# A change to a kernel

A Trainium2 kernel in Tile. Each change is traced through the code before it is run; then its result is given, and at the end why.

## The inputs

From the reference program:

~~~python
D_MODEL = 1024
BATCH = 1
SEQ = 512
DEPTH = 1
HEAD_DIM = 128
HEADS_PER_GROUP = 4
DILATION_GROUPS = ((128, 1), (512, 4), (2048, 16))
N_GROUPS = 3
ATT_WIDTH = HEADS_PER_GROUP * HEAD_DIM
QKV_WIDTH = N_GROUPS * ATT_WIDTH
BAND_BLOCK = 128
LRU_WIDTH = D_MODEL
LRU_BLOCKS = 16
LRU_BLOCK_DIM = LRU_WIDTH // LRU_BLOCKS
CONV_WIDTH = 4
LRU_C = 8.0
N_BRANCHES = 2
NORM_EPS = 1e-6
NEG_INF = -1e30
SPLIT_SIZES = (QKV_WIDTH, QKV_WIDTH, QKV_WIDTH, ATT_WIDTH, LRU_WIDTH, LRU_WIDTH, N_BRANCHES * D_MODEL)
IN_WIDTH = 3 * QKV_WIDTH + ATT_WIDTH + 2 * LRU_WIDTH + N_BRANCHES * D_MODEL
DEPTH_2 = 2
HEAD_DIM_2 = 64
GM_GROUPS = 4
GM_CHUNK = 128
GM_WIDTH = GM_GROUPS * HEAD_DIM_2
DA_HEADS = 4
DA_QK_DIM = HEAD_DIM_2 // 2
DA_V_DIM = HEAD_DIM_2
DA_QK_WIDTH = DA_HEADS * 2 * DA_QK_DIM
DA_WIDTH = DA_HEADS * DA_V_DIM
NSA_HEADS = 8
NSA_KV_GROUPS = 2
NSA_WIDTH = NSA_HEADS * HEAD_DIM_2
NSA_KV_WIDTH = NSA_KV_GROUPS * HEAD_DIM_2
CMP_LEN = 32
CMP_STRIDE = 16
SLC_LEN = 64
def setup_inputs(seed=0):
    out = dict(first_inputs(seed))
    for name, value in second_inputs(seed + 1).items():
        if name != "x":
            out[name + "_2"] = value
    return out
def setup_inputs(seed=0):
    import zlib
    import numpy as np
    out = dict(_drawn_inputs(seed))
    spreads = {}
    factors = {'b_mod': 4.075,
     'g_pre': 3.17,
     'conv_b': 6.705,
     'b_rg': 64.0,
     'b_ig': 52.069,
     'g_post': 3.913,
     'gm_ln_g_2': 8.0,
     'gm_b_s_2': 2.962,
     'da_lambda_2': 8.0,
     'da_sub_g_2': 6.299,
     'nsa_cmp_pe_2': 48.731}
    for name, (base, spread) in spreads.items():
        noise = np.random.default_rng([zlib.crc32(name.encode()), seed]).standard_normal(out[name].shape)
        drawn = base * np.exp(spread * noise) if base else spread * noise
        out[name] = __import__('jax').numpy.asarray(drawn.astype(out[name].dtype))
    for name, factor in factors.items():
        out[name] = (out[name] * factor).astype(out[name].dtype)
    return out
~~~

## The kernel

This version passes the check below. Parts that the changes do not touch are left out, as marked.

~~~python
import math
import numpy as np
import concourse.bass as bass
import concourse.tile as tile
from concourse import mybir
F32 = mybir.dt.float32
F32R = mybir.dt.float32r
AF = mybir.ActivationFunctionType
ALU = mybir.AluOpType
AX = mybir.AxisListType.X
S = 512
D = 1024
NT = 4
KD = 8
# ... lines 15 to 24 left out
NPC = _o
# ... lines 26 to 78 left out
class TagPool:
    def __init__(self, pool, bufs):
        self.pool, self.bufs = pool, bufs
    def tile(self, shape, dt, name, tag):
        return self.pool.tile(shape, dt, name=name, tag=tag, bufs=self.bufs[tag])
# ... lines 84 to 115 left out
        st, r = P.t(2), P.t(2)
        nc.vector.tensor_scalar(st, self.bc[hf][:, 0:2], 1.0 / D, EPS, op0=ALU.mult, op1=ALU.add)
        nc.gpsimd.tensor_tensor(r, st, P.mhalf.to_broadcast([128, 2]), op=ALU.pow)
# ... lines 119 to 124 left out
class NormMod(Norm):
    def __init__(self, P, xs, a, b):
# ... lines 127 to 129 left out
        self.keep, self.raw = False, []
    def step(self, c, hf):
        P, nc = self.P, self.P.nc
        hs = slice(hf * 256, (hf + 1) * 256)
        if hf == 0:
            self.hh.append(P.s(F32R))
            self.hl.append(P.s(F32R))
            if self.keep:
                self.raw.append(P.s())
        t = self.raw[c][:, hs] if self.keep else P.q()
        hi, lo = self.hh[c][:, hs], self.hl[c][:, hs]
# ... lines 141 to 152 left out
class Forms:
# ... lines 154 to 160 left out
    def sums(self):
# ... lines 162 to 166 left out
        self.t2, self.t3, self.t4 = ([[], []] for _ in range(3))
        four = [None, None]
        for k in range(4):
            t1, t2 = h.raw[k], h.raw[k + 4]
            b2 = b[:, k + 4:k + 5]
            x23 = [P.s(F32R) for _ in range(2)]
            if k % 2 == 0:
                four = [P.s(F32R) for _ in range(2)]
# ... lines 175 to 191 left out
    def over(self):
        P, h = self.P, self.h
        self.t1 = [[t[:, self.r] for t in a[0:4]] for a in (h.hh, h.hl)]
        for k in range(4):
            P.split(h.raw[k][:, self.l], self.t1[0][k], self.t1[1][k])
# ... lines 197 to 219 left out
        P, nc = self.P, self.P.nc
        hs = slice(hf * 256, (hf + 1) * 256)
        if hf == 0:
            t = P.q()
            nc.vector.scalar_tensor_tensor(t, self.xs[c][:, hs], P.col("final_g", c), self.bc[hf], op0=ALU.mult,
                                           op1=ALU.mult)
            nc.sync.dma_start(P.out[c * 128:(c + 1) * 128, hs], t)
            return
        t = self.scaled[c // 2]
        if c > 5:
            nc.vector.tensor_mul(t[:, c % 2], t[:, c % 2], self.bc[hf])
            nc.sync.dma_start(P.out[c * 128:(c + 1) * 128, hs], t[:, c % 2])
        elif c % 2:
            nc.vector.tensor_tensor(t, t, self.bc[hf][:, None, :].to_broadcast([128, 2, 256]), op=ALU.mult)
            nc.sync.dma_start(P.out[(c - 1) * 128:(c + 1) * 128, hs].rearrange("(a p) n -> p a n", a=2), t)
class Prog:
    def __init__(self, tc, A, out):
        self.tc, self.nc, self.A, self.out = tc, tc.nc, A, out
# ... lines 238 to 243 stand in the diff
        self.uid += 1
        return f"{p}{self.uid}"
    def s(self, dt=F32, shape=(128, 512)):
        return self.sp.tile(list(shape), dt, name=self.nm("s"), tag="s")
    def sm(self, shape=(128, 1280), dt=F32):
        return self.sp.tile(list(shape), dt, name=self.nm("sm"), tag="sm")
    def pT(self, shape=(128, 1280), dt=F32):
        return self.sp.tile(list(shape), dt, name=self.nm("pT"), tag="pT")
    def q(self, dt=F32, shape=(128, 256)):
        return self.sp.tile(list(shape), dt, name=self.nm("q"), tag="q")
    def t(self, n=8):
        return self.tp.tile([128, n], F32, name=self.nm("t"), tag="t")
    def acc(self):
        return self.pa.tile([128, 512], F32, name=self.nm("acc"), tag="acc")
    def att(self):
        return self.pt.tile([128, 512], F32, name=self.nm("att"), tag="att")
    def col(self, name, i=0, n=1):
        o = PC[name] + i
        return self.pc[:, o:o + n]
    def k(self, name, n, o=0):
        return self.cc[:, CC[name] + o:CC[name] + o + n]
    def evac(self, out, ps):
        self.flip ^= 1
        if self.flip:
# ... lines 268 to 284 stand in the diff
    def catch_up(self):
        for _ in range(3):
            if self.later:
                self.later.pop(0)()
    def pipeline(self, units, offs, dense=(), every=1, start=0, pin=()):
        dense = list(dense)
        for step in range(len(units) + max(offs)):
            if dense and step >= start and step % every == 0:
                f = dense.pop(0)
                if f:
                    f()
            for st, off in enumerate(offs):
                k = step - off
                if 0 <= k < len(units):
                    if step in pin:
                        with self.tc.issue_after(self.last_mm):
                            units[k][st]()
                    else:
                        units[k][st]()
        for f in dense:
            if f:
                f()
    def wload(self, pieces, kc, w):
        raw = self.wp.tile([128, kc, w], F32, name=self.nm("raw"), tag="raw")
        for c, ap in pieces:
            wd = ap.shape[1]
            self.nc.sync.dma_start(raw[:, :, c:c + wd], ap.rearrange("(k p) n -> p k n", p=128))
        return raw
# ... lines 313 to 322 left out
    def wsplit(self, src, shape):
        hi = self.wp.tile(shape, F32R, name=self.nm("hi"), tag="hi")
        lo = self.wp.tile(shape, F32R, name=self.nm("lo"), tag="lo")
# ... lines 326 to 331 left out
    def mm3(self, ps, hi, lo, xh, xl, kc):
        mm = self.nc.tensor.matmul
        for k in range(kc):
            mm(ps, hi[:, k, :], xh[k], start=(k == 0), stop=False)
        for k in range(kc):
            mm(ps, lo[:, k, :], xh[k], start=False, stop=False)
        for k in range(kc):
            self.last_mm = mm(ps, hi[:, k, :], xl[k], start=False, stop=(k == kc - 1)).ins
    def stepsF(self, pieces, w, kc, xh, xl, cb, view=None, att=()):
        st = {}
        def load():
            st["raw"] = self.wload(pieces, kc, w)
        def step(m):
            if not st:
                load()
            raw = st["raw"]
            src = raw[:, :, m * 128:(m + 1) * 128] if view is None else view(raw, m)
            hi, lo = self.wsplit(src, [128, kc, 128])
            ps = self.att() if m in att else self.acc()
# ... lines 351 to 357 stand in the diff
    def linF(self, *args, **kw):
        for f in self.stepsF(*args, **kw):
            f()
    def stepsT(self, pieces, w, xh, xl, cb, att=()):
        mm = self.nc.tensor.matmul
        st = {}
        def load():
            st["raw"] = self.wload(pieces, KD, w)
        def step(tb):
            if not st:
                load()
            if tb == 0:
                raw = st["raw"]
                st["ws"] = [self.wsplit(raw[:, 4 * a:4 * a + 4, :], [128, 4, w]) for a in range(2)]
            ws = st["ws"]
            ps = (self.att() if tb in [0] else self.acc())[:, 0:w]
            ts = slice(tb * 128, (tb + 1) * 128)
            for i, (x, part) in enumerate(((xh, 0), (xh, 1), (xl, 0))):
                for k in range(KD):
                    self.last_mm = mm(ps, x[k][:, ts], ws[k // 4][part][:, k % 4, :], start=(i == 0 and k == 0),
# ... lines 378 to 384 stand in the diff
    def linT(self, *args):
        for f in self.stepsT(*args):
            f()
    def head_loads(self, i):
        l, s = divmod(i, 3)
        if s == 1:
            w = self.A["w_in_2"][l]
            aps = w[:, 512:768], w[:, 768:1024]
        else:
            aps = self.A["ffn_w_gate_2"][l, s // 2][:, 0:256], self.A["ffn_w_up_2"][l, s // 2][:, 0:256]
        return [lambda ap=ap: self.wload([(0, ap)], KD, 256) for ap in aps]
    def head_prep(self, loads, alloc=None):
        self.pre = {}
        raws = {}
        def one(n):
            if n < 2:
                raws[n] = loads[n]()
            src = raws[n % 2][:, :, (n // 2) * 128:(n // 2 + 1) * 128]
# ... lines 403 to 405 left out
            else:
                parts = []
                for get in alloc[2 * n:2 * n + 2]:
                    w = 4 if get == self.s else KD
                    parts.append([get(shape=(128, w, 128), dt=F32R) for _ in range(KD // w)])
# ... lines 411 to 436 left out
    def head(self, cbs, xh, xl):
        self.head_half(1, xh, xl)
        for cb, (_, _, ps) in zip(cbs, self.done):
# ... lines 440 to 443 left out
    def tail(self, loads, xh, xl, upd, norm, steps=False, prep=None, wide={}, fill={}, early=0):
# ... lines 445 to 447 left out
        def operands(c, hf):
# ... lines 449 to 452 left out
            else:
                while len(ws) <= c // 2:
# ... lines 455 to 481 left out
        nxt = getattr(norm, "nxt", None)
# ... lines 483 to 531 left out
        if steps:
# ... lines 533 to 535 left out
    def mod_tasks(self, w_ap, cs, bias, dst):
        nc = self.nc
        st = {}
        def piece(k):
            def load(k):
                st[k] = self.ap_.tile([128, 1024], F32, name=self.nm("mraw"), tag="mraw")
                nc.sync.dma_start(st[k], w_ap[k * 128:(k + 1) * 128, :])
            def f():
                if k not in st:
                    load(k)
                if k == 0:
                    st["acc"] = self.ap_.tile([128, 1024], F32, name=self.nm("macc"), tag="macc")
                with self.tc.issue_after(self.last_mm):
                    if k == 0:
                        nc.vector.tensor_scalar(st["acc"], st[k], cs[:, 0:1], None, op0=ALU.mult)
                    else:
                        nc.vector.scalar_tensor_tensor(st["acc"], st[k], cs[:, k:k + 1], st["acc"],
                                                       op0=ALU.mult, op1=ALU.add)
            def ahead():
                if k not in st:
                    load(k)
            f.load = ahead
            return f
        def fin():
            acc = st["acc"]
            t = self.ap_.tile([128, 1024], F32, name=self.nm("mraw"), tag="mraw")
# ... lines 562 to 571 left out
    def half_tasks(self, l, i):
# ... lines 573 to 575 left out
        for h in range(2):
            st = {}
            def load(k, h=h, st=st):
                st[k] = self.s()
                o = i * D + h * 512
                nc.sync.dma_start(st[k], w[k * 128:(k + 1) * 128, o:o + 512])
            def piece(k, st=st, load=load):
                for n in range(k, min(k + 3, KD)):
                    if n not in st:
                        load(n)
# ... lines 586 to 588 left out
                        nc.vector.tensor_scalar(st["acc"], st[k], cs[:, 0:1], None, op0=ALU.mult)
                    else:
                        nc.vector.scalar_tensor_tensor(st["acc"], st[k], cs[:, k:k + 1], st["acc"], op0=ALU.mult,
                                                       op1=ALU.add)
# ... lines 593 to 596 left out
                        nc.tensor.matmul(ps[:, c:c + 1], st["acc"][:, c * 128:(c + 1) * 128], self.ones[:, 0:1],
                                         start=(c == 0), stop=(c == 3))
                nc.vector.tensor_tensor(dst[:, h * 4:h * 4 + 4], ps[:, 0:4], self.col("b_ada", l * 72 + i * 8 + h * 4, 4),
                                        op=ALU.add)
            out.append([lambda k=k, f=piece: f(k) for k in range(KD)] + [fin])
        return out
    def modcol(self, i):
        return self.mod[:, i * 8:(i + 1) * 8]
    def ada_tasks(self, l):
        out = []
        w = self.A["w_ada_2"][l]
        for i in range(9):
            out += self.mod_tasks(w[:, i * D:(i + 1) * D], self.cs[:, 8:16],
                                  self.col("b_ada", l * 72 + i * 8, 8), self.modcol(3 + 9 * l + i))
        return out
    def run(self):
        tc = self.tc
        with tc.tile_pool(name="cst", bufs=1) as self.cp, \
             tc.tile_pool(name="wts", bufs=1) as wp, \
             tc.tile_pool(name="ada", bufs=1) as ap_, \
             tc.tile_pool(name="tiny", bufs=24) as self.tp, \
             tc.tile_pool(name="work", bufs=1) as sp, \
# ... lines 619 to 627 stand in the diff
            for l in range(2):
                self.layer(l)
    def setup(self):
        nc, A, cp = self.nc, self.A, self.cp
        self.pc = cp.tile([128, NPC], F32, name="pc")
        nc.sync.dma_start(self.pc, A["pcol"])
        self.x = [cp.tile([128, 512], F32, name=f"x{c}") for c in range(KD)]
        for c in range(KD):
            nc.sync.dma_start(self.x[c], A["xT"][c * 128:(c + 1) * 128, :])
        self.cc = cp.tile([128, NCC], F32, name="cc")
        nc.sync.dma_start(self.cc[:, 0:128], A["cc"][:, 0:128])
        self.ident = self.k("ident", 128)
        self.ones = cp.tile([128, 128], F32, name="ones")
        nc.vector.memset(self.ones, 1.0)
        self.mhalf = cp.tile([128, 1], F32, name="mhalf")
        nc.vector.memset(self.mhalf, -0.5)
        self.euler = cp.tile([128, 1], F32, name="euler")
        nc.vector.memset(self.euler, math.e)
        self.cs = cp.tile([128, 16], F32, name="cs")
        t = self.t(16)
        nc.scalar.activation(t, self.col("c", 0, 16), AF.Tanh, scale=0.5)
        nc.vector.tensor_scalar(t, t, 1.0, 0.5, op0=ALU.add, op1=ALU.mult)
        nc.vector.tensor_mul(self.cs, t, self.col("c", 0, 16))
        self.mod = cp.tile([128, 21 * 8], F32, name="mod")
        self.der = cp.tile([128, 32], F32, name="der")
# ... lines 653 to 659 stand in the diff
        tot = {}
        for c in range(KD):
            eng = nc.gpsimd if c in (1, 4) else nc.vector
            sq = self.s()
            nc.scalar.activation(sq, self.x[c], AF.Square)
            if eng in tot:
                eng.tensor_tensor(tot[eng], tot[eng], sq, op=ALU.add)
            else:
                tot[eng] = sq
        ps = self.att()
        tot, part = tot[nc.vector], tot[nc.gpsimd]
        nc.vector.tensor_add(tot, tot, part)
        for b in range(NT):
            mm(ps[:, b:b + 1], tot[:, b * 128:(b + 1) * 128], self.ones[:, 0:1], start=True, stop=True)
        bc = self.att()
        for _ in range(1):
            mm(bc, self.ones, self.x[0], start=True, stop=True)
        r = self.t(4)
# ... lines 678 to 690 left out
        W = A["w_in"][0][:, 0:3072].rearrange("r (t g c) -> r t g c", t=2, g=3)[:, :, :, 0:128]
        raws, parts, cols, st, sums = [], [], {}, {}, {}
        done = [self.acc() if n < 2 else self.att() for n in range(6)]
        def weights(c):
            if c % 2 == 0:
                raws.append(self.wp.tile([128, 2, 2, 3, 128], F32, name=self.nm("raw"), tag="raw"))
                pair = [self.wp.tile([128, 2, 2, 2, 128], F32R, name=self.nm(n), tag=n) for n in ("hi", "lo")]
# ... lines 698 to 714 left out
        def modulation(c):
            acc = [None, None]
            apart = []
            for a in range(2):
                raw = (self.sm, self.pT)[(c * 2 + a) % 2]((128, 4, 2, 128))
                for j in range(2):
                    nc.sync.dma_start(raw[:, :, j, :], w[a * 512:(a + 1) * 512, j * D + c * 128:j * D + c * 128 + 128]
                                      .rearrange("(k p) n -> p k n", p=128))
                for k in range(4):
                    src = raw[:, k].rearrange("p j n -> p (j n)")
# ... lines 725 to 759 left out
        for c in range(KD + 1):
            if c < KD:
# ... lines 762 to 774 left out
                if c == 0:
                    with self.tc.issue_after(self.last_mm):
                        for _ in range(2):
# ... lines 778 to 786 left out
    def block1(self):
        nc, A = self.nc, self.A
        W = A["w_in"][0]
# ... lines 790 to 799 left out
        vt = {}
        oa = []
        sga = {}
        def proj_v(pair):
            for g in range(3):
                vt[g] = [self.s() for _ in range(2)]
                def cb(tb, ps, g=g):
                    nc.scalar.activation(vt[g][tb // 2][:, (tb % 2) * 256:(tb % 2) * 256 + 256], ps, AF.Copy)
# ... lines 808 to 810 left out
        def proj_qk(j):
            qk, steps = [], []
# ... lines 813 to 815 left out
            for g in range(3):
                r = []
                steps += self.stepsF(qk_pieces(j, g), 256, KD, hh, hl, lambda m, ps, r=r: cb(m, ps, r))
                qk.append(r)
            return qk, steps
# ... lines 821 to 825 left out
        def proj_ga(pair):
            self.linF([(0, W[:, 4608 + pair * 256:4608 + pair * 256 + 256])], 256, KD, hh, hl,
                      lambda m, ps: sga.update({pair * 2 + m: tsilu(ps)}))
        yh, yl = [], []
        def recurrent(p, att=(1,)):
            us, sg = [], []
            steps = self.stepsF([(0, W[:, 5120 + p * 256:5120 + p * 256 + 256])], 256, KD, hh, hl,
                                lambda m, ps: us.append(self.conv(p * 2 + m, ps)), att=att)
            steps += self.stepsF([(0, W[:, 6144 + p * 256:6144 + p * 256 + 256])], 256, KD, hh, hl,
                                 lambda m, ps: sg.append(tsilu(ps)), att=att)
            def scan():
                self.fg += self.lru(p, us, sg, yh, yl)
            return steps + [scan]
        def gate(store):
            def cb(m, ps):
                t = self.s()
                nc.scalar.activation(t, ps, AF.Tanh, scale=0.5)
                store[m] = t
            return cb
        tg = {}
        def proj_gate(p):
            tg[p] = {}
            return self.stepsF([(0, W[:, 7168 + p * 256:7168 + p * 256 + 256])], 256, KD, hh, hl, gate(tg[p]), att=(1,))
        qk = [[self.s(), self.s()] for _ in range(3)]
        for n in range(6):
            put(qk[n % 3][n // 3])(self.done[n])
        proj_v(0)
        proj_ga(0)
        for j in range(4):
            if j < 3:
                nqk, steps = proj_qk(j + 1)
            else:
# ... lines 858 to 864 stand in the diff
                self.lru_params()
            qk = nqk
        again(0, 3)
        def halved(src, hi, lo):
            nc.scalar.activation(hi, src, AF.Copy, scale=0.5)
            nc.vector.scalar_tensor_tensor(lo, src, 0.5, hi.bitcast(F32), op0=ALU.mult, op1=ALU.subtract)
        oh, ol = [], []
        for j in range(4):
            if j < 3:
                o2 = (self.sm if j < 2 else self.pT)((128, 2, 512), F32R)
                hi, lo = o2[:, 0, :], o2[:, 1, :]
            else:
                hi, lo = self.s(F32R), self.s(F32R)
            halved(oa[j], hi, lo)
            oh.append(hi)
            ol.append(lo)
        mh, ml = [], []
        for p in range(4):
            if p:
                for f in proj_gate(p):
                    f()
            ts = tg[p]
            def cb(m, ps, p=p, ts=ts):
                nc.vector.scalar_tensor_tensor(ts[m], ts[m], 1.0, ps, op0=ALU.add, op1=ALU.mult)
                nc.sync.dma_start(self.spill[p * 2 + m], ts[m])
            self.linF([(0, A["w_pa"][0][:, p * 256:p * 256 + 256])], 256, 4, oh, ol, cb, att=(1,))
# ... lines 891 to 897 stand in the diff
                      lambda m, ps: gate(tb)(p * 2 + m, ps), att=(1,))
        while self.fg:
            self.fg.pop(0)()
        again(3, 7)
        for p in range(4):
            def cb(m, ps):
                c = p * 2 + m
                m1 = self.s()
                nc.sync.dma_start(m1, self.spill[c])
                nc.vector.scalar_tensor_tensor(tb[c], tb[c], 1.0, ps, op0=ALU.add, op1=ALU.mult)
                nc.vector.tensor_add(m1, m1, tb[c])
                hi, lo = self.s(F32R), self.s(F32R)
                halved(m1, hi, lo)
                mh.append(hi)
                ml.append(lo)
            self.linF([(0, A["w_pb"][0][:, p * 256:p * 256 + 256])], 256, KD, yh, yl, cb, att=(1,))
        wo = A["w_o"][0]
        outs = []
# ... lines 916 to 919 left out
        prep = self.head_prep(self.head_loads(0), [self.sm] * 3 + [self.pT] * 2 + [self.s] * 3)
        wide = {}
        def widen(p, alloc):
            raw = self.wload([(0, wo[:, p * 256:p * 256 + 256])], KD, 256)
            for m in range(2):
                src = raw[:, :, m * 128:(m + 1) * 128]
                if alloc is None:
                    hi, lo = ([t[:, k, :] for k in range(KD)] for t in self.wsplit(src, [128, KD, 128]))
                else:
                    parts = [[self.s(F32R, (128, 4, 128)) for _ in range(2)] for _ in range(2)]
                    for a in range(2):
                        self.split(src[:, a * 4:a * 4 + 4, :], parts[0][a], parts[1][a])
                    hi, lo = ([t[k // 4][:, k % 4, :] for k in range(KD)] for t in parts)
                wide[p * 2 + m] = (hi, lo, mh, ml)
        ws = [None] * 2
        def narrow(p):
            ws[p] = self.wsplit(self.wload([(0, wo[512:1024, p * 256:p * 256 + 256])], 4, 256), [128, 4, 256])
        narrow(0)
        narrow(1)
        for p in range(2):
            self.linF([(0, wo[0:512, p * 256:p * 256 + 256])], 256, 4, mh[0:4], ml[0:4], cbo)
        widen(2, None)
        widen(3, 1)
        def last(c, hs, ps):
            if c < 4:
                nc.vector.tensor_add(outs[c][:, hs], outs[c][:, hs], ps)
            else:
# ... lines 947 to 952 stand in the diff
        self.h = self.layer_norm_spec(0)
        self.tail(ws, self.halves(mh[4:8]), self.halves(ml[4:8]), last, NormPost(self, outs, gp, self.h), prep=(),
                  wide=wide, fill={n: prep[i] for i, n in enumerate((2, 4, 5, 6))})
    def units1(self, j, qk, v, sga, oa):
        nc = self.nc
        sc = -(128.0 ** -0.5)
        jj = j % 2
        sh = {}
        def unit(i):
            n = (i + 1) * 128
            k0 = max(i - 1, 0)
            n0 = n - k0 * 128
            qs = slice(i * 128, (i + 1) * 128)
            tot = n0 + 2 * n
            nb = tot // 128
            segs = ((0, k0, n0, self.mk[0][:, 256 - n0:256]), (1, 0, n, self.mk[1][:, 512 - n:]),
                    (2, 0, n, self.mk[2][:, 512 - n:]))
            u = {}
            def score():
                sm = u["p"] = self.sm()
                mx = self.t(4)
                off = 0
                for g, kb, ng, mask in segs:
                    ps = self.att()[:, 0:ng]
                    nc.tensor.matmul(ps, qk[g][0][:, qs], qk[g][1][:, kb * 128:kb * 128 + ng], start=True, stop=True)
                    nc.vector.tensor_tensor_reduce(sm[:, off:off + ng], ps, mask, scale=sc, scalar=BIG, op0=ALU.add,
# ... lines 979 to 982 left out
                nc.scalar.activation(sm[:, 0:tot], sm[:, 0:tot], AF.Exp, bias=mn, scale=-1.0, accum_out=l)
                nc.vector.reciprocal(r, l)
                nc.gpsimd.tensor_scalar(sm[:, 0:tot], sm[:, 0:tot], r, 1.0, op0=ALU.mult, op1=ALU.mult)
            def trans():
                pT = u["pT"] = self.pT()
                for b0 in range(0, nb, 4):
# ... lines 989 to 993 left out
                    nc.scalar.activation(pT[:, b0 * 128:b1 * 128], tp[:, 0:(b1 - b0) * 128], AF.Copy)
            def pv():
# ... lines 996 to 998 left out
                for g, kb, ng, _ in segs:
                    for kk in range(kb, kb + ng // 128):
                        o = (kk % 2) * 256 + jj * 128
                        nc.tensor.matmul(sh["o"][:, qs], v[g][kk // 2][:, o:o + 128],
                                         u["pT"][:, b * 128:(b + 1) * 128], start=(b == 0), stop=(b == nb - 1))
                        b += 1
                if i == NT - 1:
                    o = self.s()
                    nc.vector.tensor_mul(o, sh["o"], sga[j])
                    oa.append(o)
# ... lines 1009 to 1056 left out
    def lru(self, p, us, sg, yh, yl):
        nc = self.nc
        st = [{}, {}]
        pair = {}
        def gates(m):
            c = p * 2 + m
            d = st[m]
            if m == 0:
                pair["s2"] = self.sm((128, 2, 512))
            pr, pi = self.att(), self.att()
            nc.tensor.matmul(pr, self.bd[0][c], us[m], start=True, stop=True)
            nc.tensor.matmul(pi, self.bd[1][c], us[m], start=True, stop=True)
# ... lines 1069 to 1079 left out
        def root():
            pair["sq"] = self.pT((128, 2, 512))
            nc.scalar.activation(pair["sq"], pair["s2"], AF.Sqrt)
        def scan(m):
            d = st[m]
            xin, q = d["ti"], d["q"]
            nc.vector.scalar_tensor_tensor(xin, xin, 1.0, us[m], op0=ALU.add, op1=ALU.mult)
# ... lines 1087 to 1090 left out
        def out(m):
            h = st[m]["q"]
            if p * 2 + m in (2, 3, 4):
                h2 = (self.sm if p == 1 else self.pT)((128, 2, 512), F32R)
# ... lines 1095 to 1103 left out
    def layer_norm_spec(self, i):
# ... lines 1105 to 1107 left out
        der = self.cp.tile([128, 16], F32, name=f"der{i}", tag="dern", bufs=2)
# ... lines 1109 to 1111 left out
        nm = NormMod(self, self.x, der[:, 0:8], md[0])
        nm.i = i
        nm.gate = der[:, 8:16]
        nm.keep = s != 1
        return nm
    def upd(self, gate):
        def f(c, hs, ps):
            x = self.x[c][:, hs]
            self.nc.vector.scalar_tensor_tensor(x, ps, gate[:, c:c + 1], x, op0=ALU.mult, op1=ALU.add)
        return f
    def layer(self, l):
        nc, A = self.nc, self.A
        self.pr = self.cp.tile([128, NPR], F32, name=f"pr{l}", tag="pr")
        nc.sync.dma_start(self.pr, A["prow"][l].partition_broadcast(128))
        for s in range(3):
            h = self.h
            nxt = self.layer_norm_spec(3 * l + s + 1) if 3 * l + s < 5 else NormFinal(self)
            if s == 1:
                self.mix(l, h.hh, h.hl, h.gate, nxt)
            else:
# ... lines 1132 to 1139 stand in the diff
        nc, A = self.nc, self.A
        wg, wu, wd = (A[f"ffn_w_{n}_2"][l, s // 2] for n in ("gate", "up", "down"))
        hh, hl = h.hh, h.hl
        upd = self.upd(h.gate)
        full = slice(0, S)
        mm = nc.tensor.matmul
        forms = Forms(self, h)
        nth = [0]
        def a_tiles():
            out = []
            for _ in range(2):
                pool = (self.sm, self.pT, self.sm, self.pT, self.sm)[nth[0] % 5]
                nth[0] += 1
                out.append(pool((128, 2, 2, 256), F32R))
            return out
        def act(pg, pu, dst, f):
            t = self.s()
            nc.scalar.activation(t, pg, AF.Tanh, scale=0.5)
            nc.vector.scalar_tensor_tensor(t, t, 1.0, pg, op0=ALU.add, op1=ALU.mult)
            nc.vector.tensor_mul(t, t, pu)
            self.split(t.rearrange("p (a n) -> p a n", a=2), dst[0][:, :, f, :], dst[1][:, :, f, :])
        def both(w4):
            hi, lo = (self.wp.tile([128, 4, 256], F32R, name=self.nm(n), tag=n) for n in ("hi", "lo"))
# ... lines 1163 to 1173 left out
        def parts():
            return [self.wp.tile([128, 4, 256], F32R, name=self.nm(n), tag=n) for n in ("hi", "lo")]
        def seven(f, dst):
# ... lines 1177 to 1184 left out
            def sums():
                p21, p22 = u["u"]
                u["s1"] = [self.s(shape=(128, 2, 256)) for _ in range(2)]
# ... lines 1188 to 1246 left out
        def down(f0, f1, aa):
            kc = f1 - f0
            out = []
            for p in range(4):
                u = {}
                def load(u=u, p=p):
                    u["w"] = self.piece(wd[f0 * 128:f1 * 128, p * 256:(p + 1) * 256], kc)
                def split(u=u):
                    u["p"] = [t[:, 0:kc, :] for t in parts()]
                    self.split(u["w"], *u["p"])
                def run(u=u, p=p):
                    hi, lo = u["p"]
                    for m in range(2):
                        cs = slice(m * 128, m * 128 + 128)
                        ps = self.att()
                        for i, (w, x) in enumerate(((hi, 0), (lo, 0), (hi, 1))):
                            for k in range(kc):
                                mm(ps.rearrange("p (a n) -> p a n", a=2), w[:, k, cs], aa[k // 2][x][:, :, k % 2, :],
                                   start=(i == k == 0), stop=(i == 2 and k == kc - 1))
                        upd(p * 2 + m, full, ps)
                out.append((load, split, run))
# ... lines 1268 to 1278 left out
        for m in range(2):
            ms = slice(m * 128, m * 128 + 128)
            ps = []
            for r in range(2):
                hi, lo = (self.wp.tile([128, KD, 128], F32R, name=self.nm(n), tag=n) for n in ("hi", "lo"))
                if r == 0:
                    self.split(rg[:, :, ms], hi, lo)
                else:
                    for a in range(2):
                        self.split(ru[a][:, :, ms], hi[:, 4 * a:4 * a + 4, :], lo[:, 4 * a:4 * a + 4, :])
                p = self.acc() if r == 0 else self.att()
                self.mm3(p, hi, lo, hh, hl, KD)
                ps.append(p)
            act(*ps, aa[1], m)
        forms.over()
        i = 3 * l + s + 1
        steps, before = [], down(0, 4, aa)
        for f0, f1 in ((4, 8), (8, 12), (12, 16), (16, 18), (18, 22)):
            aa = []
            def dst(aa=aa):
                aa.append(a_tiles())
                return aa[-1]
            new = []
            for f in range(f0, f1, 2):
                new += seven(f, dst)
            steps += new[0:2] + before + new[2:]
# ... lines 1305 to 1311 stand in the diff
        tasks += [lambda: None] * 4 + [due] * (due is not None)
        for n in range(-2 * ahead, len(steps)):
            for st, k in enumerate((n + 2 * ahead, n + ahead, n)):
                if 0 <= k < len(steps):
                    steps[k][st]()
            if n >= 0 and n % 2 == 0:
                for _ in range(2):
                    if tasks:
                        tasks.pop(0)()
        for f in tasks:
            f()
        prep = None
        if i < 6:
            prep = self.head_prep(self.head_loads(i), [self.s] * 8)
        ah, al = ([[aa[k // 2][x][:, hf, k % 2, :] for k in range(4)] for hf in range(2)] for x in range(2))
        self.tail([lambda p=p: self.piece(wd[18 * 128:22 * 128, p * 256:(p + 1) * 256], 4) for p in range(4)], ah, al, upd,
                  nxt, prep=prep, early=4)
    def rot(self, i):
        r = [self.s(), self.s()]
# ... lines 1331 to 1335 left out
        hi, lo, x = self.s(F32R), self.s(F32R), self.s()
# ... lines 1337 to 1343 left out
            nc.tensor.matmul(p2, turn, lo, start=False, stop=True)
            nc.vector.tensor_mul(out, p2, cs[1])
        def total():
            nc.vector.tensor_tensor(out, out, x, op=ALU.add)
            then()
        self.later += [products, total]
    def mix(self, l, hh, hl, gate, nxt):
        nc, A = self.nc, self.A
        W = A["w_in_2"][l]
        self.flip = 1
        wo = A["w_out_2"][l]
        lam_init = 0.8 - 0.6 * math.exp(-0.3 * l)
        G = {}
        turns = self.cp.tile([128, 256], F32R, name=f"turn{l}", tag="turn")
        self.turn = {}
        for i, hd in enumerate((32, 64)):
            self.turn[hd] = turns[:, i * 128:(i + 1) * 128]
            nc.gpsimd.tensor_copy(self.turn[hd], self.k(f"p{hd}", 128))
        cs32 = self.rot(1)
# ... lines 1363 to 1369 stand in the diff
            def spread():
                hi, lo = self.s(F32R), self.s(F32R)
                nc.scalar.activation(hi, t, AF.Copy)
                nc.vector.tensor_sub(lo, t, hi.bitcast(F32))
                dr = [self.dp.tile([128, 512], F32, name=self.nm("dr")) for _ in range(2)]
                for d, part in zip(dr, (hi, lo)):
                    nc.sync.dma_start(d, part.bitcast(F32))
                for a in range(2):
                    d = dst[2 * j + a]
                    for n, o in enumerate(order):
                        rows = slice(n * 32, n * 32 + 32)
                        if isinstance(d, list):
                            for m in range(2):
                                r = a * 64 + m * 32
                                nc.sync.dma_start(d[m][rows, :], dr[o][r:r + 32, :])
                        else:
                            nc.sync.dma_start(d[rows, :, :], dr[o][a * 64:(a + 1) * 64, :]
                                              .rearrange("(m p) n -> p m n", m=2))
            self.rope(ps, 32, cs32, t, spread)
# ... lines 1389 to 1401 left out
        d_c.load()
        d_d.load()
        self.head([lambda ps, n=n: stack(ps, n // 2, (dq, dk)[n % 2], ((0, 1, 0), (0, 0, 1))[n % 2]) for n in range(4)],
# ... lines 1405 to 1411 left out
        y0 = [self.s() for _ in range(NT)]
        nlam = self.diff_lambda(l, lam_init)
        units = []
        for i in range(NT):
            units += self.diff_units(l, i, dq, dk, dv, nlam, lam_init, y0[i][:, 256:512])
        kt, vt, qt, qn = [], [], [], []
        st = {}
        half = slice(0, 64), slice(64, 128)
        def keys(ps):
            t = self.s()
            def parts():
                kk, lo = [self.s(F32R), self.s(F32R)], [self.s(F32R), self.s(F32R)]
                for g in range(2):
                    nc.gpsimd.memset(lo[g][half[1 - g], :].bitcast(F32), 0.0)
                    for a in (g, 1 - g):
                        nc.scalar.activation(kk[g][half[a], :], t[half[g], :], AF.Copy)
                    nc.vector.tensor_sub(lo[g][half[g], :], t[half[g], :], kk[g][half[g], :].bitcast(F32))
                kt.append((kk, lo))
            self.rope(ps, 64, st["cs"], t, parts)
# ... lines 1431 to 1441 stand in the diff
                    nc.vector.tensor_sub(qq[g][half[1 - g], :], t[half[g], :], hi.bitcast(F32))
                qt.append(qq)
                qn.append(t)
            self.rope(ps, 64, st["cs"], t, parts)
        def rot64():
            st["cs"] = self.rot(0)
        def scales():
            nc.vector.tensor_scalar(gt, gt, 1.0, 0.5, op0=ALU.add, op1=ALU.mult)
        d_k = self.stepsF([(0, W[:, 2048:2176]), (128, W[:, 2304:2432])], 256, KD, hh, hl, lambda m, ps: keys(ps))
        d_q = [self.stepsF([(0, W[:, 1280 + jp * 128:1408 + jp * 128]), (128, W[:, 1536 + jp * 128:1664 + jp * 128])],
                           256, KD, hh, hl, lambda m, ps: queries(ps),
                           view=lambda raw, m: raw.rearrange("p k (g j d) -> p k j g d", g=2, j=2)[:, :, m])
               for jp in range(2)]
        d_v = lin_t((2176, 2432), 3, put(vt))
        ck, cv = (self.compress(l, i, G[i], kb, vb) for i in range(2))
        v, ws, u, *gm = self.gmlp(l, lin_t, y0)
        c0, c1, s0, s1, m0, m1 = gm
        vt.extend([self.s(), self.s()])
# ... lines 1460 to 1463 left out
        while self.later:
            self.catch_up()
        self.pipeline(units, [0, 2, 3, 4, 5], dense[1:], 1, pin=range(1))
# ... lines 1467 to 1476 left out
        while self.later:
            self.catch_up()
        upd = self.upd(gate)
        def wload2(p):
            raw = self.wp.tile([128, 4, 256], F32, name=self.nm("raw"), tag="raw")
            for g in range(2):
                nc.sync.dma_start(raw[g * 64:(g + 1) * 64, :, :],
                                  wo[512 + g * 256:768 + g * 256, p * 256:(p + 1) * 256]
                                  .rearrange("(j d) n -> d j n", j=4))
            return raw
# ... lines 1487 to 1489 left out
        zh, zl = ([[None] * 4 for _ in range(2)] for _ in range(2))
        cm = [self.cmp_unit(a, qn, kb, gt) for a in range(2)]
        units = [[f[0], lambda: None, f[1]] for f in cm]
        for i in [0, 1, 3, 2]:
            units += self.nsa_units(i, qt, kt, vt, vb, gt, cm[i // 2][2], zh, zl)
        last = self.tail([lambda p=p: wload2(p) for p in range(4)], zh, zl, upd, nxt, steps=True)
        dense = [f for p in range(4) for f in d_out(p)]
        self.pipeline(units, [0, 3, 2], dense + [None] * 5 + last[0:8], 1, start=2)
        for f in last[8:]:
            f()
    def im2col(self, l, kv, ps):
        nc = self.nc
        g4 = self.sm((128, 16, 2, 31))
# ... lines 1503 to 1512 left out
    def compress(self, l, kv, gf, kb, vb):
# ... lines 1514 to 1517 left out
        st = {}
        def first(a):
# ... lines 1520 to 1522 left out
            raw = self.wload([(0, w1[a * 1024:(a + 1) * 1024, :])], KD, 256)
            for k in range(KD):
                jj = a * 8 + k
                nc.tensor.matmul(ph[k % 2], gf[:, jj, :], raw[:, k, :], start=(jj < 2), stop=(jj > 13))
            if a == 1:
                h, t = [self.q(shape=(62, 256)) for _ in range(2)]
# ... lines 1529 to 1568 left out
    def cmp_unit(self, a, qn, kb, gt):
# ... lines 1570 to 1596 left out
        def turn():
# ... lines 1598 to 1600 left out
            u["pT"] = self.s(shape=(128, 2, 2, 128))
            nc.vector.tensor_copy(u["pT"].rearrange("p i j q -> p (i j q)"), tp)
        return [score, turn, u]
    def nsa_units(self, i, qt, kt, vt, vb, gt, cm, yh, yl):
# ... lines 1605 to 1612 left out
        def compressed():
            sh["o"] = self.att()
            for j in range(4):
                a, jj = divmod(j, 2)
                nc.tensor.matmul(sh["o"][:, j * 128:(j + 1) * 128], vb[:, jj * 128:(jj + 1) * 128], cm["pT"][:, i % 2, a],
                                 start=(j == 0), stop=False)
        def unit(br, g):
            u = {}
            def score():
                mn, ls = self.t(4), self.t(4)
                u["p"] = []
                for j in range(4):
                    ps = self.att()
                    q = qt[j][g]
# ... lines 1627 to 1640 left out
            def turn():
                pts = sh.setdefault(g, [])
                pts.clear()
                for b in range(i + 1):
# ... lines 1645 to 1648 left out
                    if b % 2 == 0:
                        pT = (self.sm, self.pT)[g]((128, 2, 512))
                    self.evac(pT[:, b % 2, :], tp)
                    pts.append(pT[:, b % 2, :])
            def values():
# ... lines 1654 to 1657 left out
                for b in range(i + 1):
                    for e in range(2):
                        c = (b % 2) * 256 + br * 128 + e * 64
                        nc.tensor.matmul(sh["o"][e * 64:(e + 1) * 64, :], vt[b // 2][:, c:c + 64], sh[e][b], start=False,
# ... lines 1662 to 1679 left out
    def diff_lambda(self, l, lam_init):
        nc = self.nc
        lf = self.pr[:, PR["lam"]:PR["lam"] + 128].rearrange("p (a b d) -> p a b d", a=2, b=2)
        pr = self.tp.tile([128, 2, 32], F32, name=self.nm("lf"), tag="lf", bufs=1)
# ... lines 1684 to 1692 left out
    def diff_units(self, l, i, dq, dk, dv, nlam, lam_init, y):
# ... lines 1694 to 1699 left out
        def unit(h):
            u = {}
            def score():
                pp = []
                mn, ls = self.t(2), self.t(2)
                for m in range(2):
                    ps = self.att()
                    q, k = (t[h][m][0:96, :] if isinstance(t[h], list) else t[h][0:96, m, :] for t in (dq, dk))
# ... lines 1708 to 1719 left out
            def trans():
# ... lines 1721 to 1723 left out
                u["pT"] = self.s()
                self.evac(u["pT"][:, 0:n], tp[:, 0:n])
            def pv():
# ... lines 1727 to 1729 left out
                for b in range(i + 1):
                    c = (b % 2) * 256 + h * 64
                    nc.tensor.matmul(o[:, h * 64:(h + 1) * 64], u["pT"][:, b * 128:(b + 1) * 128],
# ... lines 1733 to 1769 left out
        st = {}
# ... lines 1771 to 1821 left out
    I = {k: np.ascontiguousarray(v) for k, v in inputs.items()}
# ... lines 1823 to 1841 left out
~~~

## The check

Each version is built for the chip and then run in the instruction-level simulator with its race detector on. The run must end, and the outputs must be finite and agree with the reference within bounds. A version can fail by a data race, a semaphore race, a deadlock, NaN or inf, wrong values, a read of memory that it has not written, or a refusal by the build. The simulator fills memory that was never written with NaN and refuses most reads of bytes that still belong to an earlier tile. Tile gives a tile its slot at its first write; tiles of one tag take their slots in the order in which the code first writes them, while other ready work may be reordered; a deadlock over slots is found when the kernel is built.

## Change 1, to the kernel above

~~~diff
--- before.py
+++ after.py
@@ -238,6 +238,7 @@
         self.uid = 0
         self.bg, self.fg = [], []
         self.flip = 0
+        self.credit = 0.0
         self.hold = (0, None)
         self.later = []
     def nm(self, p):
@@ -268,17 +269,19 @@
             self.nc.scalar.activation(out, ps, AF.Copy)
         else:
             self.nc.vector.tensor_copy(out, ps)
-    def tick(self, n=1):
+    def tick(self, us):
         for _ in range(2):
             if self.fg:
                 self.fg.pop(0)()
-        for _ in range(n):
+        self.pace(us)
+    def pace(self, us):
+        self.credit += us / 4.8
+        while self.credit >= 1:
+            self.credit -= 1
             if self.bg:
                 self.bg.pop(0)()
-                for f in self.bg[0:2]:
-                    if hasattr(f, "load"):
-                        f.load()
-                        break
+            for f in [f for f in self.bg[0:3] if hasattr(f, "load")][0:2]:
+                f.load()
     def flush(self):
         while self.bg:
             self.bg.pop(0)()
@@ -351,7 +354,7 @@
             self.mm3(ps, hi, lo, xh, xl, kc)
             self.catch_up()
             cb(m, ps)
-            self.tick()
+            self.tick(0.7 * kc)
         out = Steps(lambda m=m: step(m) for m in range(w // 128))
         out.load = load
         return out
@@ -378,7 +381,7 @@
                                       stop=(i == 2 and k == KD - 1)).ins
             self.catch_up()
             cb(tb, ps)
-            self.tick()
+            self.tick(0.0112 * w)
         out = Steps(lambda tb=tb: step(tb) for tb in range(NT))
         out.load = load
         return out
@@ -619,9 +622,9 @@
              tc.tile_pool(name="dram", bufs=1, space=bass.MemoryType.DRAM) as self.dp, \
              tc.tile_pool(name="pacc", bufs=2, space=bass.MemoryType.PSUM) as self.pa, \
              tc.tile_pool(name="patt", bufs=6, space=bass.MemoryType.PSUM) as self.pt:
-            self.sp = TagPool(sp, {"s": 40, "q": 10, "sm": 3, "pT": 2})
+            self.sp = TagPool(sp, {"s": 39, "q": 8, "sm": 3, "pT": 2})
             self.wp = TagPool(wp, {"raw": 2, "hi": 4, "lo": 4})
-            self.ap_ = TagPool(ap_, {"macc": 1, "mraw": 2})
+            self.ap_ = TagPool(ap_, {"macc": 1, "mraw": 3})
             self.spill = [self.dp.tile([128, 512], F32, name=f"spill{c}") for c in range(KD)]
             self.setup()
             self.block1()
@@ -653,7 +656,7 @@
         self.bg += self.mod_tasks(A["w_mod"][0][:, 2 * D:3 * D], self.cs[:, 0:8], self.col("b_mod", 16, 8),
                                   self.modcol(2))
         self.bg += self.ada_tasks(0)
-        self.bg += self.ada_tasks(1)[0:45]
+        self.bg += self.ada_tasks(1)[0:27]
     def first_norm(self):
         nc, A, mm = self.nc, self.A, self.nc.tensor.matmul
         w = A["w_mod"][0]
@@ -858,7 +861,10 @@
                 *steps, scan = recurrent(0, ())
                 steps[3] = lambda f=steps[3]: (f(), scan())
                 steps += proj_gate(0)
-            self.pipeline(self.units1(j, qk, dict(vt), sga, oa), (0, 2, 4), steps[0:5] + [None] + steps[5:], 1, 0)
+            units = self.units1(j, qk, dict(vt), sga, oa)
+            for u in units:
+                u[0] = lambda f=u[0]: (f(), self.pace(6.0))
+            self.pipeline(units, (0, 2, 4), steps[0:5] + [None] + steps[5:], 1, 0)
             if j == 1:
                 proj_v(1)
                 proj_ga(1)
@@ -891,7 +897,6 @@
         for p in range(1, 4):
             for f in recurrent(p):
                 f()
-                self.tick()
         tb = {}
         for p in range(4):
             self.linF([(0, W[:, 8192 + p * 256:8192 + p * 256 + 256])], 256, KD, hh, hl,
@@ -947,6 +952,7 @@
                 if hs.start == 0:
                     outs.append(self.s())
                 nc.scalar.activation(outs[c][:, hs], ps, AF.Copy)
+        print("left", len(self.bg))
         self.flush()
         gp = self.der[:, 16:24]
         nc.vector.tensor_mul(gp, self.modcol(2), self.col("g_post", 0, 8))
@@ -1132,8 +1138,8 @@
                 self.ffn7(l, s, h, nxt)
             self.h = nxt
     def piece(self, ap, kc):
-        self.turns = (getattr(self, "turns", -1) + 1) % 3
-        raw = self.ap_.tile([128, 4, 256], F32, name=self.nm("pc"), tag=("mraw", "mraw", "macc")[self.turns])[:, 0:kc, :]
+        self.turns = (getattr(self, "turns", -1) + 1) % 4
+        raw = self.ap_.tile([128, 4, 256], F32, name=self.nm("pc"), tag=("mraw", "mraw", "mraw", "macc")[self.turns])[:, 0:kc, :]
         self.nc.sync.dma_start(raw, ap.rearrange("(k p) n -> p k n", p=128))
         return raw
     def ffn7(self, l, s, h, nxt):
@@ -1305,7 +1311,7 @@
             before = down(f0, f1, aa)
         ahead = 3
         tasks, due = [], None
-        for c in ((5, 6) if s == 0 else (7, 8)) if l == 0 else ():
+        for c in ((3, 4, 5) if s == 0 else (6, 7, 8)) if l == 0 else ():
             for *pieces, fin in self.half_tasks(1, c):
                 tasks += pieces[0:4] + [due] * (due is not None) + pieces[4:]
                 due = fin
@@ -1363,7 +1369,7 @@
         dv = [self.s(), self.s()]
         ada = lambda tag: lambda: self.ap_.tile([128, 2, 512], F32, name=self.nm("st"), tag=tag)
         two = (128, 2, 512)
-        dq = [ada("mraw")(), ada("mraw")(), ada("macc")(), [self.s() for _ in range(2)]]
+        dq = [ada(tag)() for tag in ("mraw", "mraw", "macc", "mraw")]
         dk = [self.pT(two), self.pT(two), self.sm(two), [self.s() for _ in range(2)]]
         def stack(ps, j, dst, order):
             t = self.s()
@@ -1431,11 +1437,8 @@
         def queries(ps):
             t = self.s()
             def parts():
-                if len(qt) < 3:
-                    q2 = self.ap_.tile([128, 2, 512], F32R, name=self.nm("st"), tag=("mraw", "mraw", "macc")[len(qt)])
-                    qq = [q2[:, g, :] for g in range(2)]
-                else:
-                    qq = [self.s(F32R), self.s(F32R)]
+                q2 = self.ap_.tile([128, 2, 512], F32R, name=self.nm("st"), tag=("mraw", "mraw", "macc", "mraw")[len(qt)])
+                qq = [q2[:, g, :] for g in range(2)]
                 for g in range(2):
                     hi = qq[g][half[g], :]
                     nc.scalar.activation(hi, t[half[g], :], AF.Copy)
~~~

### Trace

1. Hunks in order.
 - `self.credit = 0.0` is initialised in `__init__`.
 - `tick(us)` and the new `pace(us)` replace the count with paid time, and up to two `.load` calls follow each popped task.
 - `tick(0.7 * kc)` and `tick(0.0112 * w)` are the callers in `stepsF` and `stepsT`.
 - Tag bufs: "s" 40 to 39, "q" 10 to 8, "mraw" 2 to 3.
 - `ada_tasks(1)[0:45]` becomes `[0:27]`.
 - The first stage of each attention unit also calls `pace(6.0)`, one `self.tick()` is removed, and a print is added.
 - `piece` rotates over three "mraw" and one "macc".
 - `half_tasks` takes columns 3,4,5 and then 6,7,8.
 - `dq[3]` moves from two "s" tiles to "mraw".
 - `qt[3]` moves the same way.

2. Does the space still fit? An "s" tile [128,512] F32 is 2048 bytes per partition, a "q" tile is 1024, and an "mraw" tile [128,1024] is 4096. The change is -2048 - 2048 + 4096 = 0, so the total is exactly the old one.

3. Can `pace` overrun three "mraw" slots?
 - Middle trip: popping piece 3 leaves `bg[0:3]` as p4, p5, p6, so p4 and p5 are loaded and p3's slot frees after its vector op.
 - End of a column: popping p6 leaves p7, fin, p0', and p0' is loaded. Popping p7 leaves fin, p0', p1', and p1' is loaded.
 - Then `fin` takes its "mraw" tile `t`. First writes run p7, p0', p1', t, so t takes p7's slot, which is free once p7's accumulate is done.
 - p2' then needs a slot from p0' or t, and both finish without it. "macc" has one slot, handed from `fin` to the next p0'.
 - `if k not in st` stops a double load, and each `mod_tasks` has its own `st`. No cycle arises here.

4. Is `credit` or `last_mm` read before it is set? `credit` is set in `__init__`. `first_norm` already uses `issue_after(self.last_mm)`, and `stepsF` sets it before ticking. Printed callers of `tick` all pass a value; the left-out lines cannot be checked for one.

5. Are all modulation columns written before use?
 - The slice 0:27 is three columns of eight pieces and one `fin`, that is columns 0, 1, 2 of layer 1. `self.flush()` in `block1` finishes them before any `layer` call.
 - Columns 3, 4, 5 run in the ffn of layer 0, s = 0, and 6, 7, 8 in that of s = 2. Leftovers run in `for f in tasks: f()`.
 - Spec 3 is built at layer 0, s = 2 and wants columns 0 to 2. Specs 4 and 5 are built in layer 1. All nine columns are covered in time.

6. `piece`: any four consecutive calls take three "mraw" and one "macc", which matches the slots. `dq` uses three "mraw" and one "macc". `dq[3]` is now a [128,2,512] tile, so `isinstance(d, list)` takes the `d[rows, :, :]` branch and the reader takes `t[h][0:96, m, :]`; the indices agree. `qt[3]` waits for a `dq` slot, whose last reads are the score matmuls. Those reads do not need `qt`, and `q2[:, g, :]` has the shape of the old tiles. No fault is visible.

7. Does 39 "s" slots suffice in `block1`? During j = 2, steps 0 to 3 hold hh and hl 16, vt 6, qk 6, up to 4 of the new qk, oa 2 and sga 2, that is 36. The current qk dies after the fourth score, before the last new pair and `o` are written. This place has room.

8. Does 39 suffice at the tail of `block1`? The holdings are mh and ml 16, `widen(3, 1)` 2 x 4 = 8, the prep list with three `self.s` entries of two tiles each 6, and outs up to 8. That is 38 at the most. It appears to fit; the left-out `NormPost` lines are not counted.

9. Does 39 suffice at the tail of the ffn with l = 0, s = 2? Here i = 3, and `if i < 6` calls `self.head_prep(self.head_loads(i), [self.s] * 8)`.
 - For each n from 0 to 3, `alloc[2 * n:2 * n + 2]` gives two `get`s. With `get == self.s`, w is 4 and `range(KD // w)` makes two tiles. That is 4 x 2 x 2 = 16 tiles of "s".
 - `nxt` is `layer_norm_spec(3)`, with s = 0 by the `divmod` form seen in `head_loads`, and `nm.keep = s != 1` is true.
 - `NormMod.step` at `hf == 0` appends one hh, one hl and one raw per c: 8 x 3 = 24 tiles of "s".
 - The sum is 16 + 24 = 40: the old bufs exactly, one over the new 39.

10. Do the 40 really overlap, or does some tile leave early?
 - The weights: `self.head` calls `self.head_half(1, xh, xl)` after the tail, and `self.done` still carries triples `(_, _, ps)`. The prepared parts serve half 0 and then half 1. Half 1 contracts over all eight c with columns 256 to 511, so it needs hh[7] and hl[7].
 - The norm tiles: raw[c] is read by `Forms.sums` and by `over`, `P.split(h.raw[k][:, self.l], ...)`, in the next ffn. hh and hl are read by `mm3(p, hi, lo, hh, hl, KD)` after the head. None is released before half 1 of the head.

11. Does it close into a cycle? With 16 weight tiles and 23 norm tiles written, the 24th norm tile (of c = 7) finds no slot. Its first write waits for the release of a weight tile. The first such release waits for the head's half 1, which comes behind half 0, and half 0 reads what the blocked tile must produce. The norm tiles wait for still later readers. Reordering ready work cannot help, since every release lies behind the blocked write.
 - Lines 403 to 405 and the order inside `tail` are left out. A branch there sending some n elsewhere, or a prep task placed after the norm, would weaken the count. The eight-entry list matches four n with two entries each, so the printed lines show all of them in "s".

12. Are the other ffn tails alike? After s = 0 the next norm has keep false, so 16 + 16 = 32. Layer 1, s = 2 has i = 6 and makes no prep. Only the passage from layer 0 to layer 1 needs 40. The two "s" tiles saved by `dq[3]` and the two by `qt[3]` lie in `mix` and do not relieve it. The "q" tag at 8 holds short temporaries; its peak cannot be formed from the printed lines.

13. Weighing: the paced background work, the modulation columns and the "mraw" rotations hold. The one strong fault is the "s" tag at 39 against 40 tiles live together when the norm before layer 1 is written beside its prepared head weights. No schedule escapes that as far as the printed lines show. The forecast is a slot deadlock found when the kernel is built, ahead of any numeric result.

Verdict before the run: it deadlocks (chance of passing: 14 in 100).

### Result

The version deadlocked.

~~~text
DeadlockException: Deadlock detected!
Tile pc3069_17241 (needed by I-17242, InstDMACopy from kernel.py::1143) is waiting for a slot of tag 'macc' of pool 'ada' (bufs=1); all of that tag's slots are held by pc3059_17221.
Tile hi3060_17223 (needed by I-17225, InstActivation from kernel.py::324) is waiting for a slot of tag 'hi' of pool 'wts' (bufs=4); all of that tag's slots are held by hi3043_17077, hi3046_17106, hi3050_17143, hi3053_17172.
Tile der5_20549 (needed by I-20550, InstTensorScalarPtr from kernel.py::1115) is waiting for a slot of tag 'dern' of pool 'cst' (bufs=2); all of that tag's slots are held by der3_13069, der4_16902.
Tile pc3068_17239 (needed by I-17240, InstDMACopy from kernel.py::1143) is waiting for a slot of tag 'mraw' of pool 'ada' (bufs=3); all of that tag's slots are held by pc3058_17219, pc3062_17227, pc3065_17233.
Tile raw3122_17651 (needed by I-17652, InstDMACopy from kernel.py::314) is waiting for a slot of tag 'raw' of pool 'wts' (bufs=2); all of that tag's slots are held by raw3057_17217, raw3091_17409.
Tile s3007_16752 (needed by I-16756, InstTensorScalarPtr from kernel.py::151) is waiting for a slot of tag 's' of pool 'work' (bufs=39); all of that tag's slots are held by s2927_16413, s2928_16414, s2929_16415, s2930_16416, s2933_16441, s2934_16442, s2935_16443, s2936_16444, s2944_16484, s2945_16485, s2946_16486, s2947_16487, s2955_16532, s2956_16533, s2957_16534, s2958_16535, s2976_16653, s2977_16654, s2978_16655, s2979_16659, s2980_16660, s2981_16661, s2985_16684, s2986_16685, s2987_16686, s2988_16690, s2989_16691, s2990_16692, s2993_16713, s2994_16714, s2995_16715, s2997_16721, s2998_16722 [cut]
Tile acc3045_17081 (needed by I-17082, InstMatmult from kernel.py::338) is waiting for a slot of tag 'acc' of pool 'pacc' (bufs=2); all of that tag's slots are held by acc3009_16757, acc3011_16759.
If the tiles on a line above must be live at the same time, raise bufs= for their tag or give some of them another tag.
[cut]
~~~

## Trying a fix

Steps 9 to 11 found this fault. In the message, s3007_16752 waits at kernel.py::151 with bufs=39; s2927 to s2958 match 16 prepared tiles, and the cut list then likely holds 23 norm tiles. One prepared entry must leave "s" for the free "sm" slot, at no cost in space.

~~~diff
--- before.py
+++ after.py
@@ -1329,5 +1329,5 @@
         prep = None
         if i < 6:
-            prep = self.head_prep(self.head_loads(i), [self.s] * 8)
+            prep = self.head_prep(self.head_loads(i), [self.s] * 4 + [self.sm if i == 3 else self.s] + [self.s] * 3)
         ah, al = ([[aa[k // 2][x][:, hf, k % 2, :] for k in range(4)] for hf in range(2)] for x in range(2))
         self.tail([lambda p=p: self.piece(wd[18 * 128:22 * 128, p * 256:(p + 1) * 256], 4) for p in range(4)], ah, al, upd,
~~~

At i = 3 one "sm" tile replaces two "s" tiles, so 14 + 24 = 38 fit in 39. By the five-way rotation, 22 `a_tiles` tiles leave the last four in two "sm" and two "pT" slots; the third "sm" slot frees after `down(16, 18)`. A wide entry paired with a narrow one already occurs in `block1`. The risks are a left-out user of "sm" in the tail and a later fault in layer 1, which the deadlock hid. Passing is likely. Chance of passing: 82 in 100.

The patched version passed the check.

The pass confirms that 14 + 24 tiles fit in 39 slots; it was not run on a chip. The patch cures the fault for the check and keeps the whole change, giving up the spare "sm" slot during that tail. "One prepared entry must leave" is too strong: a fortieth slot paid for elsewhere, or a "pT" or "sm" home for a norm tile where one is free, would also answer. The count of 22 `a_tiles` tiles rests partly on left-out lines.

## Why change 1 failed

The rule comes from the code and the message: once all slots of a tag are held, the next tile gets one only when an older tile is released, and a release that depends on the waiting tile never comes. The `head_prep` and `NormMod` lines also stand in the passing kernel, where `"s": 40` just sufficed for the 40 tiles and protected them.

On a chip. The build stops while the instructions are being ordered, so no program exists and nothing reaches a chip.

The trace in hindsight. The forecast was right, and by the real cause; steps 9 to 11 decided it. Steps 10 and 11 rested partly on left-out lines, the body of `head_half` and the order inside `tail`; the message bears them out in that all 16 weight tiles are still held. That also settles step 11's doubt about lines 403 to 405. Step 12's doubt about "q" at 8 is settled, since the patched version passes with 8. The credit pacing, the column split and the three "mraw" slots of steps 3, 5 and 6 stand unchanged in that version. Step 8's sum of 38 still omits `NormPost`, but 39 slots suffice there.

To carry over. When a change lowers the slots of a shared tag, recount the tiles that must be live together and compare the largest sum with the new count. Stages that overlap are the first places to look, here the prepared head weights beside the kept norm tiles at the passage from layer 0 to layer 1.
